# A change to a kernel

A Trainium2 kernel in raw Bass. Each change is traced through the code before it is run; then its result is given, and at the end why.

## The inputs

From the reference program:

~~~python
D_MODEL = 1024
BATCH = 1
SEQ = 512
DEPTH = 4
N_MIXERS = 4
EPS = 1e-6
CONV_WIDTH = 1024
CONV_K = 3
FOX_HEADS = 8
FOX_HEAD_DIM = 128
FOX_WIDTH = FOX_HEADS * FOX_HEAD_DIM
Q_BLOCK = 128
GDN_HEADS = 8
GDN_HEAD_DIM = 128
GDN_WIDTH = GDN_HEADS * GDN_HEAD_DIM
GDN_CONV_K = 4
GDN_CHUNK = 64
SWA_HEADS = 16
SWA_KV_HEADS = 4
SWA_GROUP = SWA_HEADS // SWA_KV_HEADS
SWA_HEAD_DIM = 64
SWA_WIDTH = SWA_HEADS * SWA_HEAD_DIM
SWA_KV_WIDTH = SWA_KV_HEADS * SWA_HEAD_DIM
WINDOW = 128
ROPE_THETA = 10000.0
N_CONV_LAYERS = (DEPTH + 3) // 4
N_FOX_LAYERS = (DEPTH + 2) // 4
N_GDN_LAYERS = (DEPTH + 1) // 4
N_SWA_LAYERS = DEPTH // 4
DEPTH_2 = 1
N_MEM = 256
SB_HEADS = 8
SB_HEAD_DIM = 64
SB_WIDTH = SB_HEADS * SB_HEAD_DIM
ML_HEADS = 4
ML_HEAD_DIM = 128
ML_WIDTH = ML_HEADS * ML_HEAD_DIM
ML_CONV = 4
ML_CHUNK = 128
XA_HEADS = 4
XA_HEAD_DIM = 128
XA_WIDTH = XA_HEADS * XA_HEAD_DIM
N_BRANCH = 3
D_FF = 2816
FF_CONV = 3
IN_TOTAL = sum(IN_SIZES)
_drawn_inputs = setup_inputs
def setup_inputs(seed=0):
    out = dict(first_inputs(seed))
    for name, value in second_inputs(seed + 1).items():
        if name != "x":
            out[name + "_2"] = value
    return out
def setup_inputs(seed=0):
    import zlib
    import numpy as np
    out = dict(_drawn_inputs(seed))
    spreads = {}
    factors = {'swa_sinks': 8.0,
     'g_mix_2': 4.313,
     'ml_conv_b_2': 64.0,
     'ml_b_i_2': 200.0,
     'ml_g_out_2': 34.358,
     'g_mem_2': 8.0,
     'xa_g_q_2': 8.0,
     'xa_g_k_2': 8.0,
     'g_ffn_2': 13.55,
     'ff_conv_b_2': 27.482}
    for name, (base, spread) in spreads.items():
        noise = np.random.default_rng([zlib.crc32(name.encode()), seed]).standard_normal(out[name].shape)
        drawn = base * np.exp(spread * noise) if base else spread * noise
        out[name] = __import__('jax').numpy.asarray(drawn.astype(out[name].dtype))
    for name, factor in factors.items():
        out[name] = (out[name] * factor).astype(out[name].dtype)
    return out
~~~

## The kernel

This version passes the check below. Parts that the changes do not touch are left out, as marked.

~~~python
from contextlib import ExitStack
import numpy as np
import concourse.bass as bass
from concourse import mybir
P = 128
T = 512
D = 1024
NT = T // P
ND = D // P
MEM = 256
FOX_H = GDN_H = 8
ML_H = XA_H = 4
# ... lines 13 to 17 left out
EPS = 1e-6
# ... lines 19 to 21 left out
def stream():
# ... lines 23 to 32 left out
        for part in (1, 2, 0, 3):
# ... lines 34 to 37 left out
        for part in range(4):
# ... lines 39 to 42 left out
        for part in range(4):
# ... lines 44 to 56 left out
    tile("ml_w_gates", 0, ND, 2 * ML_H, "xw4")
    for h in range(ML_H):
        for part in range(4):
            tile("w_ml", part * ML_H + h, ND, P, "xw4")
    for j in range(SB_H // 2):
        for part in range(3):
            tile("w_sb", part * 4 + j, ND, P, "xw4")
    for h in range(XA_H):
# ... lines 65 to 89 left out
COL_NAMES = [("norm_w", 4 * ND), ("final_norm_w", ND), ("g_mix_2", ND), ("g_mem_2", ND), ("g_ffn_2", ND),
             ("conv_w_conv", 3 * ND), ("gdn_w_conv", 4 * 3 * ND), ("gdn_norm_w", 1),
             ("ml_conv_w_2", 4 * ND), ("ml_conv_b_2", ND), ("ml_g_out_2", ML_H), ("xa_g_q_2", 1), ("xa_g_k_2", 1),
# ... lines 93 to 124 left out
def block_program(nc, a, out):
# ... lines 126 to 128 left out
    with ExitStack() as ctx:
# ... lines 130 to 132 left out
        def s(name):
            if name not in sems:
                sems[name] = ctx.enter_context(nc.semaphore(name))
            return sems[name]
# ... lines 137 to 154 left out
        ps_att = ctx.enter_context(nc.psum_tensor("ps_att", [P, 4, T], f32))
# ... lines 156 to 185 left out
        FOX_HD = ML_HD = XA_HD = P
# ... lines 187 to 191 left out
        ml_rows = nc.dram_tensor("ml_rows", (2, ML_H, T), f32, kind="Internal").ap()
# ... lines 193 to 197 left out
        A = carve()
        conv = dict(c=A(T), u=A(2 + T), t=A(T), b=A(T), z=A(T), s=A(T))
        angle = dict(pos=arena[:, 8 * T:9 * T], ang=arena[:, 9 * T:10 * T], kk=arena[:, 10 * T:11 * T])
        A = carve()
        fox = dict(q=A(2, T), k=A(2, T), v=A(2, T), z=A(2, T), L=A(NT, T), PT=A(NT, T), cb=A(T), vt=A(NT, P),
                   c=A(T), ab=A(T), r1=A(T), ones=A(T), st=A(3, NT))
        A = carve()
# ... lines 205 to 207 left out
        gdn.update(el=gdn["qd"][:, 0, :], eg=gdn["qd"][:, 1, :], r1=gdn["DT"], r2=gdn["LT"], r3=gdn["kd"], ones=gdn["QK"],
                   nwT=gdn["LT"], vn=gdn["Tm"], X=[None] + [spare[:, i, :] for i in range(6)], Uc=spare[:, 0, NT * HD:], kbg=spare[:, 6, :], vb=spare[:, 7, :])
        mem_sq = arena[:, 14 * T:14 * T + ND * MEM]
        A = carve()
# ... lines 212 to 214 left out
        A = carve()
# ... lines 216 to 218 left out
        mem_k, mem_v = mk[:, 0:XA_H, :], mk[:, XA_H:2 * XA_H, :]
        A = carve()
        A(2 * XA_H * MEM)
        ml = dict(q=A(2, T), k=A(2, T), v=A(T), o=A(2, T), u=A(3 + T), t=A(T), m=A(T), nm=A(T), M=A(T), em=A(T),
                  rn=A(T), den=A(T), t2=A(T), ST=A(W4), vt=A(NT, P), gc=A(NT, 4), sums=A(T))
        ml.update(g=ml["t2"], ones=ml["rn"], r1=ml["den"])
        A = carve()
        A(2 * XA_H * MEM)
# ... lines 227 to 236 left out
        A = carve()
        A(2 * XA_H * MEM)
        xa = dict(q=A(4, T), L=A(NT, MEM), PT=A(2, T), rn=A(XA_H, NT), st=A(3, NT))
        xa["sq"] = [xa["PT"][:, 1, :], sq[:, 1, :], sq[:, 2, :], sq[:, 0, :]]
        mg = dict(m=A(ND, T), sg=A(2, T), t=A(T))
        A = carve()
        A(8 * T)
        ff = dict(v=A(2 + T), g=A(2 + T), tv=A(T), tg=A(2, T), s=A(2, T))
        A = carve()
        A(2 * XA_H * MEM)
# ... lines 247 to 254 left out
        def tile_of(weight, i):
            return TILES[(weight, i)]
# ... lines 257 to 332 left out
        def _(dve):
            count = {}
            def made(name):
                count[name] = count.get(name, 0) + 1
                return count[name]
# ... lines 338 to 724 left out
                            dve.tensor_copy(F["S"], ps_aux[:, 0:P]).then_inc(s("gdn_state"), 1)
# ... lines 726 to 881 left out
            def memory(i):
                evac(tile_of("w_mem_kv_2", i), (mem_k if i < XA_H else mem_v)[:, i % XA_H, :], tokens=MEM, scale=rstd_mem)
# ... lines 884 to 900 left out
            gate_rows(tile_of("ml_w_gates", 0), "ml_w_gates", F["r1"][R4, :], ML_H, False)
# ... lines 902 to 913 left out
            weights(tile_of("w_ml", 0))
# ... lines 915 to 953 left out
            for r in range(ML_H + 1):
                h = r - 1
                for part in range(4):
                    if h >= 0:
                        hh, rn, den = F["t2"], F["rn"], F["den"]
# ... lines 959 to 973 left out
                        if part in (1, 2) and r == ML_H:
                            sb_tile(part - 1, 0)
                        if part == 3 and r == ML_H:
                            dve.wait_ge(s("v_turned"), VT["ml"] + ML_H)
                            sb_tile(2, 0)
                            sb_mask(0)
                            sb_mask(1)
                        if part == 2:
                            dve.wait_ge(s("ml_abs"), h + 1)
                            tt(den, den, F["em"], mx).then_inc(s("ml_den"), 1)
                            dve.wait_ge(s("ml_den"), made("ml_den"))
                            dve.wait_ge(s("ml_inv"), h + 1)
                            tt(hh, ps_att[:, 0, :], den, mult).then_inc(s("ml_h"), 1)
                            dve.wait_ge(s("ml_h"), made("ml_h"))
                        if part == 3:
                            dve.wait_ge(s("ml_rn"), h + 1)
                            dve.wait_ge(s("ml_tanh"), h + 1)
                            step(ts(hh, hh, col("ml_g_out_2", h), mult, 0.5, mult))
                            step(tt(hh, hh, rn, mult))
                            step(stt(v_tmp[:], F["o"][:, h % 2, :], 1.0, hh, add, mult))
                            split(v_tmp[:], y_hi[:, 4 + h, :], y_lo[:, 4 + h, :], "ml_y")
                    if r < ML_H:
                        t = tile_of("w_ml", part * ML_H + r)
                        if part < 2:
                            evac(t, F["u"][:, 3:3 + T])
                            if 2 * r + part:
                                dve.wait_ge(s("ml_silu"), 2 * r + part)
                            i = part * ML_H + r
                            conv_taps(F["t"], F["u"], 4, "ml_conv_w_2", ND, i, bias=col("ml_conv_b_2", i), signal="ml_conv")
                            if r == 0 and part == 1:
                                dve.wait_ge(s("rows_turned"), 2)
                                dve.tensor_copy(F["gc"].rearrange("p a b -> p (a b)"), ps_aux[:, 0:NT * 4]).then_inc(s("columns"), 1)
                                dve.wait_ge(s("columns"), made("columns"))
                        elif part == 2:
                            if r:
                                dve.wait_ge(s("v_turned"), VT["ml"] + r)
                            evac(t, F["v"])
                        else:
                            evac(t, F["o"][:, r % 2, :])
                    elif part == 0:
                        weights(tile_of("w_sb", 0))
            F = sbk
            for j in range(SB_H // 2):
                n, more = 2 * j, j < SB_H // 2 - 1
                sb_turned(j)
                if j:
                    sb_mask(n)
                    sb_mask(n + 1)
                if more:
                    sb_evac(0, j + 1)
                else:
                    evac(tile_of("w_xa", 0), xa["q"][:, 0, :])
                sb_log_weights(n)
                if more:
                    sb_evac(1, j + 1)
                else:
                    evac(tile_of("w_xa", 1), xa["q"][:, 1, :])
                sb_log_weights(n + 1)
                if j:
                    sb_out(j - 1)
                if more:
                    sb_evac(2, j + 1)
            F = xa
            evac(tile_of("w_xa", 2), F["q"][:, 2, :])
            def gate_in(n):
                evac(tile_of("w_gate", n), mg["sg"][:, n % 2, :])
                if ND <= n < 2 * ND:
                    step(stt(x[:, n - ND, :], x[:, n - ND, :], col("final_norm_w", n - ND), rstd_final[:], mult, mult))
            def gate_out(n):
                b, m = n // ND, n % ND
                dve.wait_ge(s("gate_tanh"), n + 1)
                ps, freed = take(tile_of(BRANCHES[b], m))
                dst = mg["m"][:, m, :] if b == 0 else mg["t"]
                stt(dst, mg["sg"][:, n % 2, :], 1.0, ps, add, mult).then_inc(s(freed), 1)
                dve.wait_ge(s(freed), reads(tile_of(BRANCHES[b], m)))
                if b:
                    step(tt(mg["m"][:, m, :], mg["m"][:, m, :], mg["t"], add))
            evac(tile_of("w_xa", XA_H - 1), F["q"][:, XA_H - 1, :])
            gate_in(0)
            sb_out_copy(SB_H // 2 - 1)
            for h in range(XA_H):
                st = F["st"]
                for g in range(2):
# ... lines 1057 to 1063 stand in the diff
                    gate_in(2 * h)
                else:
                    split(v_tmp[:], y_hi[:, SB_H // 2 - 1, :], y_lo[:, SB_H // 2 - 1, :], "sb_y")
                dve.wait_ge(s("sm_exp"), SM["xa"] + h + 1)
                step(dve.reciprocal(st[:, 2, :], st[:, 1, :]))
                for b in range(2):
                    half = F["L"][:, :, b * P:(b + 1) * P]
                    tt(half, half, st[:, 2, :].unsqueeze(2).to_broadcast([P, NT, P]), mult).then_inc(s("sm_p"), 1)
                    dve.wait_ge(s("sm_p"), made("sm_p"))
                gate_out(2 * h)
                for b in range(2):
                    dve.wait_ge(s("sm_turned"), SCORES["xa"] + 2 * h + b + 1)
                    dve.tensor_copy(F["PT"][:, b, :], ps_att[:, 2 + b, :]).then_inc(s("xa_pt"), 1)
                dve.wait_ge(s("xa_pt"), 2 * h + 2)
                gate_in(2 * h + 1)
                gate_out(2 * h + 1)
                dve.wait_ge(s("sm_out"), 16 + h + 1)
                dve.tensor_copy(v_tmp[:], ps_aux[:]).then_inc(s("head_out"), 1)
                dve.wait_ge(s("head_out"), made("head_out"))
                split(v_tmp[:], *y_at(8 + h), "xa_y")
            for n in range(2 * XA_H, 3 * ND):
                gate_in(n)
                gate_out(n)
                if n >= 2 * ND:
                    m = n - 2 * ND
                    step(ts(v_tmp[:], mg["m"][:, m, :], 0.5, mult))
                    split(v_tmp[:], y_hi[:, m, :], y_lo[:, m, :], "merged")
            residual([tile_of("w_o_2", m) for m in range(ND)], 5)
            F = ff
            step(dve.memset(F["v"][:, 0:2], 0.0))
            step(dve.memset(F["g"][:, 0:2], 0.0))
            dve.wait_ge(s("rstd_ready"), 7)
            def down(g):
                for m in range(ND):
                    ps, freed = take(TILES[("down", g, m)])
                    tt(x[:, m, :], x[:, m, :], ps, add).then_inc(s(freed), 1)
                    dve.wait_ge(s(freed), reads(TILES[("down", g, m)]))
            def product(c):
                dve.wait_ge(s("ff_silu"), c + 1)
                step(tt(v_tmp[:], F["tv"], F["s"][:, c % 2, :], mult))
                split(v_tmp[:], *u_at(c), "u_ready")
            for c in range(NF):
                evac(tile_of("w_up_2", c), F["v"][:, 2:2 + T])
                if c:
                    product(c - 1)
                conv_taps(F["tv"], F["v"], 3, "ff_conv_w_2", 2 * NF, c, bias=col("ff_conv_b_2", c))
                evac(tile_of("w_up_2", NF + c), F["g"][:, 2:2 + T])
                conv_taps(F["tg"][:, c % 2, :], F["g"], 3, "ff_conv_w_2", 2 * NF, NF + c, bias=col("ff_conv_b_2", NF + c), signal="ff_gate")
                if c == 8:
                    down(0)
            product(NF - 1)
            down(1)
            down(2)
        @block.scalar
        def _(act):
            count = {}
            def made(name):
                count[name] = count.get(name, 0) + 1
                return count[name]
            table = {ACT.Exp: "natural_log_exp_and_others", ACT.Ln: "natural_log_exp_and_others",
                     ACT.Silu: "silu_and_others", ACT.Tanh: "silu_and_others", ACT.Sin: "silu_and_others"}
            loaded = [None]
            def activation(o, i, func, **k):
                if func in table and table[func] != loaded[0]:
                    loaded[0] = table[func]
                    act.preload_act_table_set(loaded[0])
                return act.activation(o, i, func, **k)
            def use(func):
                if table[func] != loaded[0]:
                    loaded[0] = table[func]
                    act.preload_act_table_set(loaded[0])
            def step(ins):
                ins.then_inc(s("act_step"), 1)
                act.wait_ge(s("act_step"), made("act_step"))
            def root(o, i, signal, eps=EPS):
                step(activation(o, i, ACT.Ln, bias=eps))
                activation(o, o, ACT.Exp, scale=-0.5).then_inc(s(signal), 1)
                act.wait_ge(s(signal), made(signal))
            def square(k, m):
                if m == 0 and k:
# ... lines 1144 to 1163 left out
            root(rstd[:], ps_aux[:], "rstd_ready")
            norm_no = [1]
            def norm(tiles=None):
# ... lines 1167 to 1174 left out
                if k == 3:
                    act.wait_ge(s("mem_ss"), 1)
                    root(rstd_mem[:], ps_aux[:, 0:MEM], "rstd_mem")
                act.wait_ge(s("ss_done"), k + 1)
                root(rstd[:], ps_aux[:], "rstd_ready")
                norm_no[0] += 1
            for j in range(ND):
# ... lines 1182 to 1184 left out
                activation(conv["s"], conv["z"], ACT.Silu).then_inc(s("z_silu"), 1)
# ... lines 1186 to 1205 left out
            for r in range(FOX_H + 1):
# ... lines 1207 to 1223 left out
                if r < FOX_H:
                    act.wait_ge(bank_read(tile_of("fox_w_in", 24 + r)), reads(tile_of("fox_w_in", 24 + r)))
                    activation(F["z"][:, r % 2, :], F["z"][:, r % 2, :], ACT.Silu).then_inc(s("z_silu"), 1)
# ... lines 1227 to 1244 left out
            def gdn_tile(r, part):
# ... lines 1246 to 1260 left out
                use(ACT.Silu)
                act.wait_ge(s("gdn_conv"), 3 * r + part + 1)
                activation(dst, F["t"], ACT.Silu).then_inc(s("gdn_silu"), 1)
# ... lines 1264 to 1289 left out
            def gdn_key_norms(h):
# ... lines 1291 to 1296 left out
                step(activation(F["kss"], F["kss"], ACT.Ln, bias=EPS))
                activation(F["kr"], F["kss"], ACT.Exp, scale=-1.0)
                activation(F["kroot"], F["kss"], ACT.Exp, scale=0.5).then_inc(s("gdn_kroot"), 1)
            def gdn_head(h, fill):
# ... lines 1301 to 1306 left out
                activation(sq[:, 1, :], F["q"][:, h % 2, :], ACT.Square, scale=EPS ** 0.5 * P)
                fill(GDN_FILL["squares"])
                use(ACT.Silu)
                t = tile_of("gdn_w_in", 24 + h)
                act.wait_ge(bank_read(t), reads(t))
                activation(F["z"][:, h % 2, :], F["z"][:, h % 2, :], ACT.Silu).then_inc(s("z_silu"), 1)
# ... lines 1313 to 1339 left out
            def gdn_rms(h):
# ... lines 1341 to 1344 left out
                root(sq[:, 2, :], ps_aux[:], "gdn_rno", EPS * EPS * P)
# ... lines 1346 to 1392 left out
            def swa_silu(j):
                use(ACT.Silu)
                act.wait_ge(bank_read(tile_of("swa_w_in", 12 + j)), reads(tile_of("swa_w_in", 12 + j)))
                activation(F["z"][:, j % 3, :], F["z"][:, j % 3, :], ACT.Silu).then_inc(s("z_silu"), 1)
# ... lines 1397 to 1401 left out
                        act.wait_ge(s("sm_turned"), SCORES["swa"] + 2 * (2 * j + half) + pairs + 1)
                        b0, nb = (0, 3) if pairs == 0 else (3, 4)
                        activation(F["PT"][:, half, b0:b0 + nb, :].rearrange("p b c -> p (b c)"), ps_att[:, 2 * half + pairs, 0:nb * P], ACT.Copy).then_inc(s("swa_pt"), 1)
            swa_raw(0)
            for j in range(ND):
                if j < ND - 1:
                    swa_raw(j + 1)
                use(ACT.Exp)
                for half in range(2):
                    n, L, st = 2 * j + half, F["L"][2 * half + j % 2], F["st"][:, 4 * half:4 * half + 4, :]
                    act.wait_ge(s("sm_max"), SM["swa"] + n + 1)
                    activation(L[:, 0, P:], L[:, 0, P:], ACT.Exp, bias=st[:, 0, 0:1], accum_out=st[:, 1, 0:1])
                    for i in range(1, NT):
                        activation(L[:, i, :], L[:, i, :], ACT.Exp, bias=st[:, 0, i:i + 1], accum_out=st[:, 1, i:i + 1])
                    activation(st[:, 2, :], st[:, 0, :], ACT.Exp, bias=sinks[:, n:n + 1]).then_inc(s("sm_exp"), 1)
                if j:
                    swa_turned(j - 1)
                L, st = F["L"][2 + j % 2], F["st"][:, 4:8, :]
                act.wait_ge(s("swa_recip"), 2 * j + 2)
                activation(L[:, 0, P:], L[:, 0, P:], ACT.Copy, scale=st[:, 3, 0:1])
                for i in range(1, NT):
                    last = activation(L[:, i, :], L[:, i, :], ACT.Copy, scale=st[:, 3, i:i + 1])
                last.then_inc(s("swa_p1"), 1)
                if j < ND - 1:
                    swa_silu(j)
                if j == ND - 2:
                    swa_silu(j + 1)
            swa_turned(ND - 1)
            act.wait_ge(s("swa_pt"), 4 * ND)
            for m in range(ND):
                t = tile_of("swa_w_out", m)
                act.wait_ge(bank_read(t), reads(t))
                activation(xw_hi[:, m, :], x[:, m, :], ACT.Copy, scale=mix_w[:, m:m + 1]).then_inc(s("x_ready"), 1)
                if m == 0:
                    act.wait_ge(s("ss_done"), 4)
                if m > 2:
                    act.wait_ge(s("sq_added"), 3 * (ND - 1) + 2 * (m - 2))
                at = 1 + m % 2 if m else 0
                activation(sq[:, at, :], x[:, m, :], ACT.Square).then_inc(s("sq_ready"), 1)
                activation(sq2[:, at, :], x[:, m, :], ACT.Square, scale=col("final_norm_w", m)).then_inc(s("sq_ready"), 1)
            use(ACT.Exp)
            act.wait_ge(s("sq_added"), 5 * (ND - 1))
            act.wait_ge(s("ss_done"), 5)
            step(activation(sq2[:, 1, :], ps_aux[:], ACT.Ln, bias=EPS))
            activation(sq2[:, 2, :], sq2[:, 1, :], ACT.Exp, scale=-1.0).then_inc(s("final_root"), 1)
            activation(rstd_final[:], sq2[:, 1, :], ACT.Exp, scale=-0.5).then_inc(s("rstd_ready"), 1)
            act.wait_ge(s("rstd_ready"), made("rstd_ready"))
            act.wait_ge(s("mix_mean"), 1)
            root(sq2[:, 1, :], sq2[:, 0, :], "rstd_ready")
            norm_no[0] += 2
            act.wait_ge(bank_read(tile_of("w_mem_kv_2", XA_H - 1)), reads(tile_of("w_mem_kv_2", XA_H - 1)))
            activation(sq[:, 0:2, :].rearrange("p a b -> p (a b)"), mem_k.rearrange("p a b -> p (a b)"), ACT.Square).then_inc(s("xa_ksq"), 1)
            F = ml
            R4 = slice(0, 4)
            act.wait_ge(s("softplus_in"), 3)
            step(activation(F["em"][R4, :], F["r1"][R4, :], ACT.Abs))
            step(activation(F["em"][R4, :], F["em"][R4, :], ACT.Exp, scale=-1.0))
            activation(F["em"][R4, :], F["em"][R4, :], ACT.Ln, bias=1.0).then_inc(s("softplus_out"), 1)
            act.wait_ge(s("softplus_out"), made("softplus_out"))
            for g in range(2):
                act.wait_ge(s("xa_kss"), g + 1)
                root(F["ST"][:, g * T:(g + 1) * T], ps_att[:, g, :], "xa_krn")
            def ml_row(i, h):
                act.dma_start(F[("M", "em")[i]], ml_rows[i, h].partition_broadcast(P)).then_inc(s(("ml_M", "ml_m")[i]), 16)
            act.wait_ge(s("rows_ready"), 3)
            for i, name in enumerate(("nm", "m")):
                act.dma_start(ml_rows[i], F[name][R4, :]).then_inc(s("rows_out"), 16)
            act.wait_ge(s("rows_out"), 64)
            ml_row(0, 0)
            ml_row(1, 0)
            def sb_copies(j):
                for at, bank, n, size, half in ((0, 3, 1, T, 0), (0, 2, 2, T, 1), (T, 1, 3, T, 0), (T, 0, 4, T, 1), (2 * T, 3, 5, 2 * P, 0), (2 * T, 2, 6, 2 * P, 1)):
                    act.wait_ge(s("sb_z"), 6 * j + n)
                    activation(sbk["L"][(2 * j + half) % 4][:, at:at + size], ps_att[:, bank, 0:size], ACT.Copy, scale=HD ** -0.5).then_inc(s("sb_L"), 1)
                act.wait_ge(s("sb_L"), 6 * (j + 1))
            def sb_logs(n):
                L, t = sbk["L"][n % 4], sbk["after"][n % 2]
                act.wait_ge(s("sb_masked"), 2 * (n + 1))
                step(activation(t, L, ACT.Abs))
                step(activation(t, t, ACT.Exp, scale=-1.0))
# ... lines 1482 to 1487 stand in the diff
                    if h >= 0:
                        if part == 0:
                            act.wait_ge(s("ml_m"), 16 * (h + 1))
                            activation(F["em"], F["em"], ACT.Exp).then_inc(s("ml_em"), 1)
                            act.wait_ge(s("ml_em"), made("ml_em"))
                            for j in range(NT):
                                act.wait_ge(s("ml_diff"), NT * h + j + 1)
                                d = F["ST"][:, OFF[j]:OFF[j] + T - j * P]
                                activation(d, d, ACT.Exp).then_inc(s("ml_decay"), 1)
                                act.wait_ge(s("ml_decay"), made("ml_decay"))
                            if h < ML_H - 1:
                                ml_row(0, h + 1)
                            act.wait_ge(s("v_turned"), VT["ml"] + h + 1)
                            activation(F["vt"].rearrange("p a b -> p (a b)"), ps_aux[:], ACT.Copy).then_inc(s("v_out"), 1)
                            act.wait_ge(s("v_out"), made("v_out"))
                        if part == 1:
                            t = tile_of("w_ml", 3 * ML_H + h)
                            act.wait_ge(bank_read(t), reads(t))
                            activation(F["o"][:, h % 2, :], F["o"][:, h % 2, :], ACT.Tanh, scale=0.5).then_inc(s("ml_tanh"), 1)
                        if part == 2:
                            act.wait_ge(s("ml_pv"), h + 1)
                            activation(F["den"], ps_att[:, 1, :], ACT.Abs).then_inc(s("ml_abs"), 1)
                            act.wait_ge(s("ml_abs"), made("ml_abs"))
                            use(ACT.Ln)
                            act.wait_ge(s("ml_den"), h + 1)
                            step(activation(F["den"], F["den"], ACT.Ln))
                            activation(F["den"], F["den"], ACT.Exp, scale=-1.0).then_inc(s("ml_inv"), 1)
                            act.wait_ge(s("ml_inv"), made("ml_inv"))
                            act.wait_ge(s("ml_h"), h + 1)
                            activation(sq[:, 0, :], F["t2"], ACT.Square).then_inc(s("ml_sq"), 1)
                            act.wait_ge(s("ml_sq"), made("ml_sq"))
                            if h < ML_H - 1:
                                ml_row(1, h + 1)
                        if part == 3 and r == ML_H:
                            sb_copies(0)
                        if part == 3:
# ... lines 1524 to 1534 stand in the diff
                activation(xa["sq"][h], xa["q"][:, h, :], ACT.Square).then_inc(s("xa_qsq"), 1)
            def sb_weights(n):
                act.wait_ge(s("sb_logw"), n + 1)
                activation(sbk["L"][n % 4], sbk["L"][n % 4], ACT.Exp).then_inc(s("sb_exp"), 1)
            def sb_turned(n):
                act.wait_ge(s("sb_turned"), n + 1)
                act.wait_ge(s("sb_o"), n // 2)
                for a, b in ((2 * T, W4), (T, 2 * T), (0, T)):
                    activation(sbk["PT"][n % 2][:, a:b], ps_att[:, a // T, 0:b - a], ACT.Copy).then_inc(s("sb_PT"), 1)
            for j in range(SB_H // 2):
                last = j == SB_H // 2 - 1
                if j:
                    sb_copies(j)
                sb_logs(2 * j)
                if j:
                    sb_turned(2 * j - 1)
                if last:
                    xa_square(0)
                sb_logs(2 * j + 1)
                sb_weights(2 * j)
                if not last:
                    sb_turned(2 * j)
                    sb_weights(2 * j + 1)
            F = xa
            def gate(n):
                act.wait_ge(bank_read(tile_of("w_gate", n)), reads(tile_of("w_gate", n)))
# ... lines 1561 to 1578 stand in the diff
                gate(n)
            norm([tile_of("w_o_2", m) for m in range(ND)])
            for c in range(NF):
                act.wait_ge(s("ff_gate"), c + 1)
                activation(ff["s"][:, c % 2, :], ff["tg"][:, c % 2, :], ACT.Silu).then_inc(s("ff_silu"), 1)
                act.wait_ge(s("ff_silu"), made("ff_silu"))
        @block.tensor
        def _(pe):
            waited = {}
            def need(name, n):
                if n > waited.get(name, 0):
                    pe.wait_ge(s(name), n)
                    waited[name] = n
            at = [0, 0]
            y_layer = {"conv_w_out": 0, "fox_w_out": 1, "gdn_w_out": 2, "swa_w_out": 3}
            def project(chunks):
                for _ in range(chunks):
                    n, k = at
                    weight, i, k0, kc, c, operand, tokens, first, last, t = UNITS[n]
                    bank, kk = t % BANKS, k0 + k
                    if k == 0:
                        need("w_split", n + 1)
                        if first and t >= BANKS:
                            need(f"evacuated{bank}", reads(t - BANKS))
                    if operand.startswith("xw"):
                        need("xw_ready", ND * int(operand[2:]) + kk + 1)
                    if weight in GATES:
                        for col0, m, to, tokens in gate_tiles(weight, c):
                            ins = pe.matmul(ps_lin[to:to + m, bank, 0:tokens.stop - tokens.start], gate_w[:, k, col0:col0 + m], x[:, k, tokens],
                                            start=k == 0, stop=k == kc - 1)
                        if k == kc - 1:
                            ins.then_inc(s("unit_done"), 1)
                        at[:] = (n, k + 1) if k < kc - 1 else (n + 1, 0)
                        continue
                    if operand.startswith("xw"):
                        hi, lo = xw_hi[:, kk, :], xw_lo[:, kk, :]
                    elif operand == "mem":
                        need("mem_ready", kk + 1)
                        hi, lo = (z[:, (kk % 2) * MEM:(kk % 2 + 1) * MEM] for z in y_at(8 + kk // 2))
                    else:
                        base = {"w_ml_out_2": 4, "w_xa_out_2": 8}.get(operand, 0)
                        ready = {"w_sb_out_2": ("sb_y", kk + 1), "w_ml_out_2": ("ml_y", kk + 1), "w_xa_out_2": ("xa_y", kk + 1),
                                 "merged": ("merged", kk + 1), "u": ("u_ready", kk + 1)}.get(operand)
                        need(*(ready or ("y_ready", ND * y_layer[weight] + kk + 1)))
                        hi, lo = u_at(kk) if operand == "u" else y_at(base + kk)
                    wh, wl = w_piece(n, k, c)
                    o = ps_lin[0:c, bank, 0:tokens]
                    pe.matmul(o, wh, hi, start=first and k == 0, stop=False)
                    pe.matmul(o, wh, lo, start=False, stop=False)
                    ins = pe.matmul(o, wl, hi, start=False, stop=last and k == kc - 1)
                    if k == kc - 1:
                        ins.then_inc(s("unit_done"), 1)
                    at[:] = (n, k + 1) if k < kc - 1 else (n + 1, 0)
            def three_one(k, j):
                n = at[0] + j
                weight, i, _, kc, c, operand, tokens, first, last, t = UNITS[n]
                if k == 0:
                    need("w_split", n + 1)
                    if t == FOURTH:
                        pe.wait_ge(s("gdn_U"), 7 * GDN_H)
                    else:
                        need(f"evacuated{t % BANKS}", reads(t - BANKS))
                need("y_ready", ND * y_layer[weight] + k + 1)
                wh, wl = w_piece(n, k, c)
                o = ps_att[:, 3, :] if t == FOURTH else ps_lin[0:c, t % BANKS, 0:tokens]
                pe.matmul(o, wh, y_hi[:, k, :], start=k == 0, stop=False)
                pe.matmul(o, wh, y_lo[:, k, :], start=False, stop=False)
                ins = pe.matmul(o, wl, y_hi[:, k, :], start=False, stop=k == kc - 1)
                if k == kc - 1:
                    ins.then_inc(s("unit_done"), 1)
            def three(k0, k1):
                for k in range(k0, k1):
                    for j in range(BANKS):
                        three_one(k, j)
                if k1 == ND:
                    at[:] = (at[0] + BANKS, 0)
            def tile(n=1):
                for _ in range(n):
                    t = UNITS[at[0]][9]
                    while at[0] < len(UNITS) and UNITS[at[0]][9] == t:
# ... lines 1659 to 1982 left out
            pe.wait_ge(bank_read(tile_of("w_mem_kv_2", 2 * XA_H - 1)), reads(tile_of("w_mem_kv_2", 2 * XA_H - 1)))
            pe.wait_ge(bank_read(tile_of("w_mem_kv_2", 2 * XA_H - 2)), reads(tile_of("w_mem_kv_2", 2 * XA_H - 2)))
            for i in range(2 * XA_H):
# ... lines 1986 to 2009 left out
                        if i != 2:
                            ins.then_inc(s("sb_z"), 1)
            for r in range(ML_H + 1):
                h = r - 1
                b = h % 2
                for part in range(4):
                    if h >= 0:
                        if part == 0:
                            pe.wait_ge(s("xa_v"), 2)
                            pe.wait_ge(s("xa_k"), 2)
                            pe.wait_ge(s("ml_st"), NT * h)
                            pe.wait_ge(s("ml_silu"), 2 * h + 2)
                            pe.wait_ge(s("ml_h"), h)
                            for j in range(NT):
                                mm(ps_att[:, j, j * P:], blk(F["k"][:, b, :], j), F["q"][:, b, j * P:]).then_inc(s("ml_scores"), 1)
                        if part == 1:
                            pe.wait_ge(bank_read(tile_of("w_ml", 2 * ML_H + h)), reads(tile_of("w_ml", 2 * ML_H + h)))
                            pe.wait_ge(*aux("v_out", FOX_H + h + 1))
                            for j in range(NT):
                                last = tr(blk(ps_aux, j), blk(F["v"], j))
                                if j == NT - 1:
                                    last.then_inc(s("v_turned"), 1)
                        if part == 2:
                            pe.wait_ge(s("v_out"), FOX_H + h + 1)
                            pe.wait_ge(s("ml_st"), NT * (h + 1))
                            for j in range(NT):
                                mm(ps_att[:, 0, j * P:], F["vt"][:, j, :], F["ST"][:, OFF[j]:OFF[j] + T - j * P], j == 0, j == NT - 1)
                            pe.wait_ge(s("ml_sums"), (NT - 1) * (h + 1))
                            mm(ps_att[:, 1, 0:P], mat("ones"), F["ST"][:, 0:P], True, False)
                            mm(ps_att[:, 1, P:], mat("ones"), F["sums"][:, P:], False, True).then_inc(s("ml_pv"), 1)
                        if part == 3 and r == ML_H:
                            project(1)
                            pe.wait_ge(s("ml_h"), ML_H)
                            sb_scores(0)
                        if part == 3:
                            pe.wait_ge(*aux("ml_rn", h + 1))
                            pe.wait_ge(s("ml_sq"), h + 1)
                            mm_last(ps_aux[:], mat("mean_h"), sq[:, 0, :]).then_inc(s("ml_ss"), 1)
                    if 0 < r < ML_H or r == 0 and part >= EARLY or r == ML_H and part < BANKS:
                        tile()
            F = sbk
            def sb_weights(n, scored):
                pe.wait_ge(s("sb_exp"), n + 1)
                pe.wait_ge(s("sb_PT"), 3 * n)
                pe.wait_ge(s("sb_L"), 6 * (scored + 1))
                for b in (2, 0, 3, 1):
                    for i in range(b, NT):
                        at = OFF[b] + (i - b) * P
                        last = tr(ps_att[:, at // T, at % T:at % T + P], blk(F["L"][n % 4][:, Q_AT[i]:], b))
                last.then_inc(s("sb_turned"), 1)
            def sb_pv(j):
                pe.wait_ge(s("sb_PT"), 6 * (j + 1))
                pe.wait_ge(*aux("head_out", j + 17))
                for b in range(NT):
                    for half in range(2):
                        d = slice(half * HD, (half + 1) * HD)
                        last = mm(ps_aux[d, b * P:], sbk["vt"][j % 2][:, b, d], sbk["PT"][half][:, OFF[b]:OFF[b] + T - b * P], b == 0, b == NT - 1)
                last.then_inc(s("sb_o"), 1)
            def sb_turn(j):
                pe.wait_ge(bank_read(tile_of("w_sb", 8 + j)), reads(tile_of("w_sb", 8 + j)))
                pe.wait_ge(*aux("sb_v", j + 1))
                for i in range(NT):
                    last = tr(blk(ps_aux, i), blk(F["v"], i))
                last.then_inc(s("v_turned"), 1)
            def sb_last_tile(n, pieces):
                project(pieces)
                sb_weights(n, n // 2)
                project(ND - pieces)
            for j in range(SB_H // 2):
                if j:
                    sb_scores(j)
                    sb_turn(j)
                    tile()
                    sb_weights(2 * j - 1, j)
                else:
                    tile()
                    sb_turn(0)
                tile()
                if j:
                    sb_pv(j - 1)
# ... lines 2090 to 2102 stand in the diff
            tile()
            sb_pv(SB_H // 2 - 1)
            F = xa
            for h in range(XA_H):
                pe.wait_ge(bank_read(tile_of("w_xa", h)), reads(tile_of("w_xa", h)))
                for i in range(NT):
                    last = mm(ps_att[:, i // 2, (i % 2) * MEM:(i % 2 + 1) * MEM], blk(F["q"][:, h, :], i), mem_k[:, h, :])
# ... lines 2110 to 2116 stand in the diff
                    pe.wait_ge(s("sm_p"), SCALED["xa"] + 2 * h + b + 1)
                    for i in range(NT):
                        last = tr(blk(ps_att[:, 2 + b, :], i), F["L"][:, i, b * P:(b + 1) * P])
                    last.then_inc(s("sm_turned"), 1)
                tile(2)
                pe.wait_ge(s("xa_pt"), 2 * (h + 1))
                pe.wait_ge(*aux("head_out", h + 21))
                for b in range(2):
                    last = (mm_last if b else mm)(ps_aux[:], blk(mem_v[:, h, :], b), F["PT"][:, b, :], not b, bool(b))
                last.then_inc(s("sm_out"), 1)
            tile(4 * ND)
            tile(ND)
            tile()
            sum_squares(6)
            while at[0] < len(UNITS):
                project(1)
def column(v):
    return np.ascontiguousarray(v.reshape(-1, P).T)
def weight_tiles(w, cols=P):
    k, n = w.shape
    return np.ascontiguousarray(w.reshape(k // P, P, n // cols, cols).transpose(2, 1, 0, 3).reshape(n // cols, P, -1))
def kernel(**inputs):
    from concourse import bacc
    from concourse.bass_utils import run_bass_kernel_spmd
    i = {k: np.asarray(v) for k, v in inputs.items()}
    fox, gdn, win = i["fox_w_in"][0], i["gdn_w_in"][0], i["w_in_2"][0]
    at = np.cumsum([0, 512, 512, 512, 512, 512, 512, 512, 4, 4, 512, 3072])
    arrays = {
        "x": np.ascontiguousarray(i["x"][0].T.reshape(ND, P, T)),
        "mem": np.ascontiguousarray(i["mem_2"][0].T.reshape(ND, P, MEM).transpose(1, 0, 2).reshape(P, -1)),
        "positions": np.ascontiguousarray(np.broadcast_to(i["positions"], (P, T))),
        "sinks": np.ascontiguousarray(np.broadcast_to(i["swa_sinks"], (P, SWA_H))),
        "freq": inv_freq(), "mats": constants(),
        "cols": np.ascontiguousarray(np.concatenate([column(i[n]) for n, _ in COL_NAMES], axis=1)),
        "rows": np.ascontiguousarray(np.stack([np.resize(i[n][0], 8) for n in ROW_NAMES], axis=1)),
        "fox_w_f": weight_tiles(fox[:, 4096:], FOX_H), "fox_w_in": weight_tiles(fox[:, :4096]),
        "gdn_w_gates": weight_tiles(gdn[:, 4096:], 2 * GDN_H),
        "gdn_w_in": weight_tiles(gdn[:, :4096]),
        "w_sb": weight_tiles(win[:, 0:at[3]]), "w_ml": weight_tiles(win[:, at[3]:at[7]]),
        "ml_w_gates": weight_tiles(win[:, at[7]:at[9]], 2 * ML_H),
        "w_xa": weight_tiles(win[:, at[9]:at[10]]), "w_gate": weight_tiles(win[:, at[10]:]),
    }
    for n in WEIGHTS:
        if n not in arrays:
            arrays[n] = weight_tiles(i[n][0])
    nc = bacc.Bacc("TRN2", target_bir_lowering=False, num_devices=1)
    args = {n: nc.dram_tensor("in_" + n, v.shape, mybir.dt.from_np(v.dtype), kind="ExternalInput").ap() for n, v in arrays.items()}
    out = nc.dram_tensor("out", (ND, P, T), mybir.dt.float32, kind="ExternalOutput").ap()
    block_program(nc, args, out)
    r = run_bass_kernel_spmd(nc, [{"in_" + n: v for n, v in arrays.items()}], core_ids=[0])
    return np.ascontiguousarray(r.results[0]["out"].reshape(D, T).T)[None]
~~~

## The check

Each version is built for the chip and then run in the instruction-level simulator with its race detector on. The run must end, and the outputs must be finite and agree with the reference within bounds. A version can fail by a data race, a semaphore race, a deadlock, NaN or inf, wrong values, a read of memory that it has not written, or a refusal by the build. The simulator fills memory that was never written with NaN and refuses most reads of bytes that still belong to an earlier tile.

## Change 1, to the kernel above

~~~diff
--- before.py
+++ after.py
@@ -1057,7 +1057,7 @@
                     dve.wait_ge(s("sm_scores"), SCORES["xa"] + 2 * h + g + 1)
                     last = dve.tensor_reduce(st[:, 0, 2 * g:2 * g + 2], ps_att[:, g, :].rearrange("p (a b) -> p a b", a=2), AX.X, mx)
                 step(last)
-                dve.wait_ge(s("xa_qrn"), 1)
+                dve.wait_ge(s("xa_qrn"), 2 if h else 1)
                 stt(st[:, 0, :], st[:, 0, :], -1.0, F["rn"][:, h, :], mult, mult).then_inc(s("sm_max"), 1)
                 dve.wait_ge(s("sm_max"), made("sm_max"))
                 if h:
@@ -1482,6 +1482,10 @@
                 activation(t, t, ACT.Ln, bias=1.0)
                 act.wait_ge(s("sb_logw"), n)
                 activation(sbk["pos"], L, ACT.Relu).then_inc(s("sb_log"), 1)
+            def ml_silu(r, part):
+                act.wait_ge(s("ml_conv"), 2 * r + part + 1)
+                activation((F["k"] if part else F["q"])[:, r % 2, :], F["t"], ACT.Silu).then_inc(s("ml_silu"), 1)
+                act.wait_ge(s("ml_silu"), made("ml_silu"))
             for r in range(ML_H + 1):
                 h = r - 1
                 for part in range(4):
@@ -1524,11 +1528,10 @@
                             act.wait_ge(s("ml_ss"), h + 1)
                             root(F["rn"], ps_aux[:], "ml_rn")
                     if r < ML_H:
-                        t = tile_of("w_ml", part * ML_H + r)
-                        if part < 2:
-                            act.wait_ge(s("ml_conv"), 2 * r + part + 1)
-                            activation((F["q"] if part == 0 else F["k"])[:, r % 2, :], F["t"], ACT.Silu).then_inc(s("ml_silu"), 1)
-                            act.wait_ge(s("ml_silu"), made("ml_silu"))
+                        if part == 0 or part == 1 and r == 0:
+                            ml_silu(r, part)
+                        if part == 3 and r:
+                            ml_silu(r, 1)
             F = sbk
             def xa_square(h):
                 act.wait_ge(bank_read(tile_of("w_xa", h)), reads(tile_of("w_xa", h)))
@@ -1561,18 +1564,21 @@
                 activation(mg["sg"][:, n % 2, :], mg["sg"][:, n % 2, :], ACT.Tanh, scale=0.5).then_inc(s("gate_tanh"), 1)
             sb_weights(SB_H - 1)
             xa_square(1)
+            act.wait_ge(s("xa_qss"), 1)
+            root(F["rn"][:, 0, :], ps_att[:, 3, 0:NT], "xa_qrn", XA_HD * EPS)
             sb_turned(SB_H - 2)
             xa_square(2)
             sb_turned(SB_H - 1)
             xa_square(3)
-            act.wait_ge(s("xa_qss"), 1)
-            root(F["rn"].rearrange("p a b -> p (a b)"), ps_att[:, 3, 0:XA_H * NT], "xa_qrn", XA_HD * EPS)
             for h in range(XA_H):
                 st = F["st"]
                 act.wait_ge(s("sm_max"), SM["xa"] + h + 1)
                 for i in range(NT):
                     last = activation(F["L"][:, i, :], ps_att[:, i // 2, (i % 2) * MEM:(i % 2 + 1) * MEM], ACT.Exp, scale=F["rn"][:, h, i:i + 1], bias=st[:, 0, i:i + 1], accum_out=st[:, 1, i:i + 1])
                 last.then_inc(s("sm_exp"), 1)
+                if h == 0:
+                    act.wait_ge(s("xa_qss"), 2)
+                    root(F["rn"][:, 1:, :].rearrange("p a b -> p (a b)"), ps_att[:, 3, NT:XA_H * NT], "xa_qrn", XA_HD * EPS)
                 gate(2 * h)
                 gate(2 * h + 1)
             for n in range(2 * XA_H, 3 * ND):
@@ -2090,13 +2096,14 @@
                 if j < SB_H // 2 - 1:
                     sb_last_tile(2 * j, 5 if j else 6)
             F = xa
-            def xa_squares():
-                pe.wait_ge(s("xa_qsq"), XA_H)
-                for h in range(XA_H):
+            def xa_squares(heads):
+                pe.wait_ge(s("xa_qsq"), heads[-1] + 1)
+                for h in heads:
                     for i in range(NT):
                         last = mm(ps_att[:, 3, h * NT + i:h * NT + i + 1], blk(xa["sq"][h], i), mat("ones")[:, 0:1])
                 last.then_inc(s("xa_qss"), 1)
             tile()
+            xa_squares((0,))
             F = sbk
             sb_last_tile(SB_H - 2, 4)
             sb_weights(SB_H - 1, SB_H // 2 - 1)
@@ -2110,7 +2117,7 @@
                     if i % 2:
                         last.then_inc(s("sm_scores"), 1)
                 if h == 0:
-                    xa_squares()
+                    xa_squares((1, 2, 3))
                 tile(2 if h else 1)
                 pe.wait_ge(s("xa_pt"), 2 * h)
                 for b in range(2):
~~~

### Trace

1. The diff, in order.
   - DVE, xa loop: the `xa_qrn` wait becomes 2 for h ≥ 1 and stays 1 for h = 0.
   - ACT: new helper `ml_silu(r, part)`, touching `F["t"]`, `F["q"]`/`F["k"]`, `ml_conv`, `ml_silu`.
   - ACT, ml loop: the k-side Silu of r = 1..3 moves from part 1 to part 3, and the local `t` goes.
   - ACT: the one root over `ps_att[:, 3, 0:16]` splits into columns 0:4 (before `sb_turned(6)`) and 4:16 (after the h = 0 Exps).
   - PE: `xa_squares(heads)`; head 0 is issued before `sb_last_tile(6, 4)`, heads 1 to 3 stay after the h = 0 scores. `xa_qss` now reaches 2.

2. Counts of `ml_silu`. r = 0: parts 0 and 1 give 1 and 2. r = 1: part 0 gives 3, part 3 gives 4. r = 3: 7, then 8. The Silus keep their order, so every threshold keeps its meaning. The `ml_conv` waits are 2r+1 and 2r+2, which the DVE reaches in that order.

3. Can the deferred Silu find `F["t"]` overwritten? The next `conv_taps` into `F["t"]` is (r+1, 0), after `dve.wait_ge(s("ml_silu"), 2 * r + part)`, which is 2(r+1), the count that the deferred Silu provides. The DVE head work in parts 2 and 3 uses `t2`, `rn`, `den`, `o`. Lines 959 to 973 are not printed. For `F["k"][:, r % 2]`, the earlier reader is the scores of head r-2 in PE iteration r-1. ACT at r has passed `ml_pv` for head r-1, which comes later on PE. Closed on the printed lines.

4. Does deferral form a cycle? At r = 1, ACT part 2 waits for `ml_pv`, `ml_den`, `ml_h`, and part 3 for `ml_ss` 1. DVE at (1, 1) needs `ml_silu` 3, supplied at ACT part 0. PE first needs `ml_silu` 4 at (2, 0), after its part 3 matmul has raised `ml_ss` to 1. DVE part 3 needs `ml_rn` and `ml_tanh`, both issued before the moved Silu. No cycle. `activation` reloads the table when Silu follows Exp, and the removed `t` has no later user, since part 1 assigns its own.

5. Head 0's squares on PE: `pe.wait_ge(s("xa_qsq"), 1)`. ACT gives it in `xa_square(0)` at j = 3, after `sb_copies(3)` and `sb_turned(5)`. `sb_turned(5)` needs `sb_turned` 6 from PE's `sb_weights(5, 3)`, already issued. The w_xa 0 tile is PE's first tile of j = 3, and its evacuation on DVE needs nothing from the new block. So the wait is met.

6. Is bank 3 free when columns 0:4 are written? Its last readers are the bank 3 copies of `sb_copies(3)`, closed by `act.wait_ge(s("sb_L"), 24)` ahead of `xa_square(0)`. PE also waited for `sb_L` 24 in `sb_weights(5, 3)`. The following `sb_weights` 6 and 7 write `ps_att[:, at // T, ...]` within W4, which ACT copies out of banks 2, 1 and 0 only. ACT's early root therefore has bank 3 to itself once `xa_qss` is 1.

7. ACT waits for `xa_qss` 1 after `sb_weights(7)` and `xa_square(1)`. PE issues the squares before `sb_last_tile(6, 4)`, with no dependence on that ACT point. `xa_square(1)` needs the w_xa 1 evacuation, already produced in j = 3. No deadlock. Earlier writing of `F["rn"][:, 0, :]` could meet a live sbk buffer, but sbk's layout is in left-out lines, so nothing is claimed.

8. Shapes: `rn[:, 0, :]` is [128, 4] against columns 0:4; `rn[:, 1:, :]` flattens to [128, 12] against 4:16. PSUM is read by ScalarE and written by TensorE, both legal. DVE reads row 0 after `xa_qrn` 1 and rows 1 to 3 after 2, and `root` signals each once.

9. Can the second squares group collide with the first root's read? PE waits for `xa_qsq` 4, and `xa_square(3)` is issued after `root`, whose Ln is waited for by `step`. Closed.

10. Who reuses bank 3 after the second squares, and is the second root's read finished? The reader, on ACT at h = 0:
    `last.then_inc(s("sm_exp"), 1)`, then `act.wait_ge(s("xa_qss"), 2)`, then Ln from `ps_att[:, 3, NT:XA_H * NT]`.
    The writer, on PE at h = 0, b = 1: `tr(blk(ps_att[:, 2 + b, :], i), ...)`, that is bank 3, all 512 columns, columns 4:16 included.

11. PE's waits before that writer. `tile(1)` waits for weights, an evacuated bank and operand readiness, all fed by DVE. Then `xa_pt` ≥ 0, which is empty, then `sm_p` ≥ SCALED+1 and ≥ SCALED+2. DVE raises `sm_p` after `sm_exp` SM+1, the reciprocal and two multiplies. Its only `xa_qrn` wait in h = 0 is for 1, the first root. The `gate_out(0)` wait on `gate_tanh`, which would follow ACT's second root, comes after both `sm_p` increments.

12. Could another edge close it? In the old order, root preceded the Exps, so `sm_exp` then `sm_p` covered the read. In the new order `sm_exp` fires on the last Exp, ahead of the Ln. The DVE wait for `xa_qrn` 2 is at h = 1, after `xa_pt` 2, itself after `sm_turned` for b = 1. It constrains nothing in the h = 0 transposes. Same-queue order on PE puts squares before transposes, but says nothing of ACT's read. No line orders the Ln read with the PE write.

13. The Trainium skill's PSUM page says that a TensorE write and a ScalarE read of one bank × quadrant at once collide, and asks for a semaphore guard by bank. Here even the bytes are the same. In time the Ln probably precedes DVE's reciprocal and multiplies, so values may well be right, but a detector that needs an ordering edge finds none.

14. Weighing: the ml deferral, the first root and the counts hold on the printed lines, and no cycle appears. The missing edge on `ps_att` bank 3 between ACT's second root and PE's h = 0, b = 1 transposes is present on every schedule. The forecast is a data race report there, ahead of any value difference.

Verdict before the run: it fails with a data race (chance of passing: 6 in 100).

### Result

The version failed with a data race.

~~~text
PsumBankConflict: PSUM bank conflict (core 0): PE WRITE(ps_att) and the earlier Activation READ(ps_att) both use PSUM bank 6, partitions 0-31, and nothing orders them: the earlier instruction is Activation instruction #805 and engine PE is only synchronized with Activation instructions through #804.
Prior Instruction I-8583 : ACT Activation wait:S[xa_qss]>=2 out=[dt.float32@arena_set+6148:[[13072, 128], [1, 12]]] in=[dt.float32@ps_att_set+1540:[[2048, 128], [1, 12]], 0.000128, 1, 0] func=ActivationFunctionType.Ln  update:S[act_step]++1
Current Instruction I-17495 :  PE Matmult wait:S[sm_p]>=42 out=[dt.float32@ps_att_set+1536:[[2048, 128], [1, 128]]] in=[dt.float32@mats_set:[[1536, 128], [1, 128]], dt.float32@arena_set+4224:[[13072, 128], [1, 128]]] start_tensor_calc=True stop_tensor_calc=True is_transpose=True tile_size=(128, 128) tile_position=(0, 0) 
~~~

## Trying a fix

Step 10 found this: Activation #805 is the second root's Ln on `ps_att` columns 4:16 (I-8583), and I-17495, behind `sm_p` 42, is the b = 1 transpose into that bank. PE must wait for `xa_qrn` 2; placed there, the wait spares b = 0.

~~~diff
--- before.py
+++ after.py
@@ -2122,4 +2122,6 @@
                 pe.wait_ge(s("xa_pt"), 2 * h)
                 for b in range(2):
+                    if h == 0 and b:
+                        pe.wait_ge(s("xa_qrn"), 2)
                     pe.wait_ge(s("sm_p"), SCALED["xa"] + 2 * h + b + 1)
                     for i in range(NT):
~~~

`root` waits for its Ln by `act_step` before the Exp that raises `xa_qrn`, so count 2 proves the read finished. ACT reaches it after `sm_exp` and `xa_qss` 2, both supplied by work PE has already issued, so no cycle forms. Two is the final count. The remaining risk is a later fault hidden by the stop, such as a left-out layout; the printed lines show none. Chance of passing: 93 in 100.

The patched version passed the check.

The run confirms that the report is gone and no other appears; the patched version was not run on a chip. The patch cures the fault and gives up the overlap of head 0's b = 1 transposes with the second root. "PE must wait" is too strong: DVE could wait before its second `sm_p`. "both supplied by work PE has already issued" is wrong for `sm_exp`: ACT raises it itself, after DVE's `sm_max`.

## Why change 1 failed

The rule is one of order by bank and quadrant. The Trainium skill's PSUM page says that a TensorE write and a ScalarE read in one bank and quadrant at once raise `PSUM_COLLISION`, and the read may return wrong data. A chip is exposed whenever the two overlap, and a late Ln would read transposed weights. How often they would meet was not run. Before the change the single root preceded the Exps, whose signal therefore covered its read.

The trace in hindsight. The forecast was right. Steps 10 to 12 decided it, and they hold.

Step 3 leaves lines 959 to 973 open, and step 7 leaves the sbk layout open. The patched version keeps both the moved Silu and the early root, and its pass supports them in the simulator. Step 13's timing, "the Ln probably precedes", is a guess that no run settles.

To carry over. When a PSUM read is moved behind the semaphore increment that used to cover it, follow that increment to the next access of the same bank and quadrant on another engine. Check that some wait at or before that access is met only after the moved read.
